# A change to a kernel

A Trainium2 kernel in Tile. Each change is traced through the code before it is run; then its result is given, and at the end why.

## The inputs

From the reference program:

~~~python
D_MODEL = 1024
BATCH = 1
SEQ = 512
DEPTH = 1
CHUNK = 64
CONV_CH = D_MODEL
CONV_WIDTH = 31
SG_WIDTH = D_MODEL
SG_HEADS = 8
SG_HEAD_DIM = SG_WIDTH // SG_HEADS
SG_BLOCK = 128
N_GROUPS = 4
EXPERTS_PER_GROUP = 8
N_EXPERTS = N_GROUPS * EXPERTS_PER_GROUP
TOP_K = 2
D_EXPERT = D_MODEL // 2
EXPERT_BLOCK = 256
IN_COLS = 2 * CONV_CH + 2 * SG_WIDTH + 2 * D_MODEL
EPS = 1e-6
kernel_name = "hybrid_conformer_gmlp_hmoe_block"
_drawn_inputs = setup_inputs
def setup_inputs(seed: int = 0) -> dict:
    key = jax.random.key(seed)
    ks = jax.random.split(key, 28)
    L, D = DEPTH, D_MODEL
    nrm = lambda k, shape, s: jax.random.normal(k, shape, jnp.float32) * s
    return {
        "x": nrm(ks[0], (BATCH, SEQ, D), 1.0),
        "norm_mix_g": 1.0 + nrm(ks[1], (L, D), 0.02),
        "w_in": nrm(ks[2], (L, D, IN_COLS), D ** -0.5),
        "b_in": nrm(ks[3], (L, IN_COLS), 0.02),
        "conv_w": nrm(ks[4], (L, CONV_WIDTH, CONV_CH), CONV_WIDTH ** -0.5),
        "conv_b": nrm(ks[5], (L, CONV_CH), 0.02),
        "conv_ln_g": 1.0 + nrm(ks[6], (L, CONV_CH), 0.02),
        "conv_ln_b": nrm(ks[7], (L, CONV_CH), 0.02),
        "w_conv_out": nrm(ks[8], (L, CONV_CH, D), CONV_CH ** -0.5),
        "b_conv_out": nrm(ks[9], (L, D), 0.02),
        "sg_ln_g": 1.0 + nrm(ks[10], (L, SG_WIDTH), 0.02),
        "sg_ln_b": nrm(ks[11], (L, SG_WIDTH), 0.02),
        "w_sg": nrm(ks[12], (L, SG_HEADS, SG_BLOCK, SG_BLOCK), SG_BLOCK ** -0.5),
        "b_sg": 1.0 + nrm(ks[13], (L, SG_HEADS, SG_BLOCK), 0.02),
        "w_sg_out": nrm(ks[14], (L, SG_WIDTH, D), SG_WIDTH ** -0.5),
        "b_sg_out": nrm(ks[15], (L, D), 0.02),
        "w_out": nrm(ks[16], (L, D, D), D ** -0.5),
        "b_out": nrm(ks[17], (L, D), 0.02),
        "norm_ffn_g": 1.0 + nrm(ks[18], (L, D), 0.02),
        "w_router_group": nrm(ks[19], (L, D, N_GROUPS), D ** -0.5),
        "b_router_group": nrm(ks[20], (L, N_GROUPS), 0.01),
        "w_router_expert": nrm(ks[21], (L, D, N_EXPERTS), D ** -0.5),
        "b_router_expert": nrm(ks[22], (L, N_EXPERTS), 0.01),
        "w_expert_gate": nrm(ks[23], (L, N_EXPERTS, D, D_EXPERT), D ** -0.5),
        "w_expert_up": nrm(ks[24], (L, N_EXPERTS, D, D_EXPERT), D ** -0.5),
        "w_expert_down": nrm(ks[25], (L, N_EXPERTS, D_EXPERT, D), D_EXPERT ** -0.5),
        "norm_final_g": 1.0 + nrm(ks[26], (D,), 0.02),
    }
def setup_inputs(seed=0):
    import zlib
    import numpy as np
    out = dict(_drawn_inputs(seed))
    spreads = {}
    factors = {'conv_ln_g': 17.69,
     'conv_ln_b': 19.413,
     'b_conv_out': 13.057,
     'sg_ln_g': 23.862,
     'sg_ln_b': 22.137,
     'b_sg': 21.276,
     'b_router_group': 34.952,
     'b_router_expert': 23.284,
     'norm_final_g': 7.834,
     'conv_b': 2.85,
     'b_sg_out': 8.0,
     'b_out': 7.282,
     'norm_ffn_g': 6.158}
    for name, (base, spread) in spreads.items():
        noise = np.random.default_rng([zlib.crc32(name.encode()), seed]).standard_normal(out[name].shape)
        drawn = base * np.exp(spread * noise) if base else spread * noise
        out[name] = __import__('jax').numpy.asarray(drawn.astype(out[name].dtype))
    for name, factor in factors.items():
        out[name] = (out[name] * factor).astype(out[name].dtype)
    return out
~~~

## The kernel

This version passes the check below. Parts that the changes do not touch are left out, as marked.

~~~python
from contextlib import ExitStack
import numpy as np
import concourse.bass as bass
import concourse.tile as tile
from concourse import mybir
F32 = mybir.dt.float32
FR = mybir.dt.float32r
I32 = mybir.dt.int32
F16 = mybir.dt.float16
AF = mybir.ActivationFunctionType
ALU = mybir.AluOpType
AX = mybir.AxisListType
PSUM = bass.MemoryType.PSUM
DRAM = bass.MemoryType.DRAM
# ... lines 15 to 24 stand in the diff
EPS = 1e-6
PAD = CW - 1
BIG = 1.0e30
(V_BA1, V_BA2, V_BU, V_BGB, V_BGA, V_BCO, V_BSO, V_CB, V_CG, V_CBB, V_SG, V_SB) = range(12)
R_GM, R_BV, R_GF, R_BO, R_GN, R_BS, R_BR = (0, 1024, 2048, 3072, 4096, 5120, 6144)
ROWS = 6144 + 36
def pack(x, norm_mix_g, w_in, b_in, conv_w, conv_b, conv_ln_g, conv_ln_b, w_conv_out, b_conv_out,
         sg_ln_g, sg_ln_b, w_sg, b_sg, w_sg_out, b_sg_out, w_out, b_out, norm_ffn_g,
         w_router_group, b_router_group, w_router_expert, b_router_expert,
         w_expert_gate, w_expert_up, w_expert_down, norm_final_g):
# ... lines 35 to 47 left out
    for s, w in ((5, wso), (4, wco)):
        for j in range(4):
            ch.append(chunk(win[s, 2 * j], win[s, 2 * j + 1]))
            ch.append(chunk(w[2 * j], w[2 * j + 1]))
# ... lines 52 to 62 left out
    rows = np.concatenate([a["norm_mix_g"][0], bi[3].reshape(-1), a["norm_ffn_g"][0], a["b_out"][0],
# ... lines 64 to 66 left out
    gu = np.stack([a["w_expert_gate"][0], a["w_expert_up"][0]], axis=1).reshape(NE, 2, 2, 4, 128, DE)
# ... lines 68 to 70 left out
    return {"x": a["x"][0], "wmix": np.stack(ch), "cst": cst, "rows": rows, "wsg": wsg, "wexp": wexp}
def body(tc, nc, d, out, dbg=None):
    es = ExitStack()
    pe, act, dve, pool, sp = nc.tensor, nc.scalar, nc.vector, nc.gpsimd, nc.sync
    dbg = dbg or {}
    x, wmix, cst, rows, wsg, wexp = (d[k] for k in ("x", "wmix", "cst", "rows", "wsg", "wexp"))
    def mk(name, bufs=1, **k):
        return es.enter_context(tc.tile_pool(name=name, bufs=bufs, **k))
    keep = mk("keep")
    mp, mq = ExitStack(), ExitStack()
    big = mq.enter_context(tc.tile_pool(name="big", bufs=6))
    wsp = mq.enter_context(tc.tile_pool(name="wsp", bufs=3))
    stg = mq.enter_context(tc.tile_pool(name="stg", bufs=2))
    tmp = mp.enter_context(tc.tile_pool(name="tmp", bufs=2, side="right"))
    ddr = mk("ddr", space=DRAM)
    es.enter_context(tc.manual_schedule())
    h2d = ddr.tile([T, D], F32, name="h2d")
    yd = ddr.tile([2 * T, D], F32, name="yd")
    yo = ddr.tile([2 * T, D], F32, name="yo")
    ident = keep.tile([128, 128], F32, name="ident")
    cs = keep.tile([128, CN + KT * 36], F32, name="cs")
    eps = keep.tile([128, 1], F32, name="eps")
# ... lines 93 to 96 left out
    def rowb(c0, n):
        return bass.AP(tensor=rows.tensor, offset=rows.offset + c0, ap=[[0, 128], [1, n]])
    def rsqrt(dst, v, tmp, scale=1.0):
        act.activation(dst, v, AF.Sqrt, bias=eps, scale=scale)
        newton(dst, v, tmp, scale)
# ... lines 102 to 109 left out
    def acc():
        return ps.tile([128, 512], F32, name="acc", tag="acc")
# ... lines 112 to 123 left out
    def stage(i):
        if i < NCH:
            F[i] = stg.tile([128, 2048], F32, name=f"f{i}", tag="f")
            sp.dma_start(F[i], wmix[i])
# ... lines 128 to 171 left out
    kre, kce, hf01 = (keep.tile([128, n], F32, name=q) for q, n in (("kre", NE), ("kce", 2), ("hf01", 1)))
# ... lines 173 to 185 left out
    qt4 = keep.tile([128, 1], F32, name="qt4")
# ... lines 187 to 190 left out
    for hf in range(2):
        pe.matmul(gp[hf], ones[:1], gr[:, hf * 512:hf * 512 + 512], start=True, stop=True)
    sel = keep.tile([128, 32], F32, name="sel")
# ... lines 194 to 206 left out
    hT = pair("hT")
# ... lines 208 to 215 left out
    def head_s(b, hs=(0, 1)):
        for hf in hs:
            xx = xs[:, b, hf * 512:hf * 512 + 512]
            dve.scalar_tensor_tensor(xx, xx, st[:, NB + b:NB + b + 1], gp[hf], ALU.mult, ALU.mult)
    def head_b(b, mid=None):
        for hf in range(2):
# ... lines 222 to 247 left out
        sp.dma_start(gfp, bass.AP(tensor=rows.tensor, offset=rows.offset + R_GF, ap=[[1, 128], [128, 8]]))
# ... lines 249 to 258 left out
        for hf in range(2):
# ... lines 260 to 299 left out
        bg.append([tap(t) for t in range(CW)])
# ... lines 301 to 306 left out
    def mm_tok(p, hi, lo, mv, b, kh, ks=range(4)):
        n = 3 * ks[0]
        bs = slice(b * 128, (b + 1) * 128)
# ... lines 310 to 316 left out
    def unit_a(i):
# ... lines 318 to 320 left out
        if i == 0:
            def part(b, n, w, m):
                bs = slice(b * 256, (b + 1) * 256)
# ... lines 324 to 526 left out
    m1 = es.enter_context(tc.tile_pool(name="m1", bufs=1, side="right", reuse_waits="tile"))
    X2 = keep.tile([128, NB, D], F32, name="X2", tag="X")
# ... lines 529 to 538 left out
    def kt_(shape, name, dt=F32):
        n = int(np.prod(shape)) * (1 if dt == F16 else 2)
        c = cused[0]
        if c + n > 2 * CN:
            return keep.tile([128] + shape, dt, name=name)
        cused[0] += n
        v = cs[:, c // 2:(c + n) // 2]
        v = v if dt == F32 else v.bitcast(dt)
        names = "abcd"[:len(shape)]
        return v.rearrange(f"p ({' '.join(names)}) -> p {' '.join(names)}", **dict(zip(names, shape)))
# ... lines 549 to 560 left out
    first = {}
    def out_mm(c, kh, b, ks=range(4)):
# ... lines 563 to 567 left out
        if kh and ks[-1] == 3:
            xx = X2[:, b, c * 512:(c + 1) * 512]
            dve.tensor_tensor(xx, p, xx, ALU.add)
            act.activation(p, xx, AF.Square, accum_out=ss[:, b, c:c + 1])
    xTs = {}
    def out_tr(c, b):
        p = aux()
        for k in range(4):
            pe.transpose(p[:, k * 128:(k + 1) * 128], X2[:, b, (4 * c + k) * 128:(4 * c + k + 1) * 128], ident)
        xTs[c, b] = xT = m1.tile([128, 512], F32, name="x2T", tag=("xh", "xl")[(b + c) % 2])
        act.activation(xT, p, AF.Copy)
    def out_logits(c, b):
        xT = xTs[c, b]
        for k in range(4):
            pe.matmul(lgp[:, b * 36:b * 36 + 36], xT[:, k * 128:(k + 1) * 128], wr[:, 4 * c + k],
                      start=(c, b, k) == (0, 0, 0), stop=c == 1 and k == 3, skip_group_check=True)
    def scratch(b):
# ... lines 585 to 587 left out
        oh = scr[:, o + 256:o + 384].bitcast(F16).rearrange("p (j e) -> p j e", j=2)
        return t, ov, oh
    def route_norm(b):
        bs = slice(b, b + 1)
        dve.tensor_reduce(sr[:, 0, bs], ss[:, b], AX.X, ALU.add)
        rsqrt(sr[:, 1, bs], sr[:, 0, bs], sr[:, 2, bs], 1.0 / D)
    def route_sel(b):
        bs = slice(b, b + 1)
        t, ov, oh = scratch(b)
        lg = LG[:, b]
        dve.scalar_tensor_tensor(lg, lgp[:, b * 36:b * 36 + 36], sr[:, 1, bs], brb, ALU.mult, ALU.add)
        gl, el = lg[:, :NG], lg[:, NG:].rearrange("p (g e) -> p g e", g=NG)
        dve.tensor_reduce(gmx[:, bs], gl, AX.X, ALU.max)
        k4, km = t[0][:, :NG], t[0][:, 8:9]
        dve.scalar_tensor_tensor(k4, gl, gmx[:, bs], desc[:, :NG], ALU.is_equal, ALU.mult)
# ... lines 603 to 618 left out
    def route_rank(b):
        t, ov, oh = scratch(b)
        p = acc()
# ... lines 622 to 627 left out
        for j in range(2):
            r = rk[:, j * NB + b:j * NB + b + 1]
            dve.scalar_tensor_tensor(t[3], A[:, j, b], 1.0, p[:, :NE], ALU.mult, ALU.mult, accum_out=r)
        for j in range(2):
            r = rk[:, j * NB + b:j * NB + b + 1]
            dve.tensor_scalar(oh[:, j], slot, r, None, ALU.is_equal)
    def route_tab(b):
        t, ov, oh = scratch(b)
        for j in range(2):
            pe.matmul(tab[:, :NS], oh[:, j], ov[:, j, :NS], start=b + j == 0, stop=b + j == NB, skip_group_check=True)
            pe.matmul(tabT, ov[:, j], oh[:, j], start=False, stop=b + j == NB, skip_group_check=True)
    def h2_out(b):
        h2[b] = m1.tile([128, D], F32, name=f"h2{b}", tag="ysb", bufs=2)
        act.activation(h2[b], X2[:, b], AF.Copy, scale=sr[:, 1, b:b + 1])
        pool.dma_start(h2d[b * 128:(b + 1) * 128], h2[b])
    todo = {}
    def at(t, f, *v):
        todo.setdefault(t, []).append((f, v))
# ... lines 646 to 665 left out
            split(35, 1024)
        for f, v in todo.get(t, ()):
            f(*v)
    mq.close()
    m2 = es.enter_context(tc.tile_pool(name="m2", bufs=1, reuse_waits="tile"))
    cap = [64] * NS + [min(128 if r < NBIG else 64 if r < NMID else 32, 2 * T // (r - NS + 1)) for r in range(NS, NE)]
    order, left = list(range(NS)), {"b": list(range(NS, NBIG)), "s": list(range(NBIG, NMID)), "t": list(range(NMID, NE))}
    for c in ORDER:
        order.append(left[c].pop(0))
    rows_ = lambda r: 64 if r < NS else 128 if r < NBIG else 64 if r < NMID else 32
# ... lines 676 to 683 stand in the diff
    W, EV, nld = {}, {}, [0]
    rot, tag_of = list(SLOTS[:-1]), {}
    def wtile(k, t=None):
        if t is None:
            if k == NSLOT + 10:
                rot.insert(0, SLOTS[-1])
            t = rot.pop(0)
            if k >= len(loads) or loads[k][0] != "late":
                rot.append(t)
# ... lines 693 to 697 left out
    pads = [m2.tile([128, DE], F32, name=f"pad{q}", tag=q) for q in ("sg", "h")]
    for q in ("hh", "hl"):
        m2.tile([128, DE], F32, name=f"room{q}", tag=q)
    W0.update({k: wtile(k, SLOTS[k]) for k in lay if SLOTS[k] >= 7})
    inflight, scattered = [], []
    after = mybir.DependencyInfo(mybir.DependencyClass.Sync, mybir.DependencyReason.DATA)
    def throttle(ins):
        inflight.append(ins)
        if len(inflight) > DEEP:
            tc.add_manual_dep(ins.ins, inflight[-1 - DEEP].ins.name, after, reason="loads in turn")
    def piece():
        k = nld[0]
        if k >= len(loads) or (loads[k][0] == "Y" and not scattered):
            return
        nld[0] += 1
        n, q = loads[k]
        W[n, q] = W0.pop(k) if k in W0 else wtile(k)
# ... lines 715 to 717 left out
        if n == "Y":
            Y = W[n, q].rearrange("p (b c) -> p b c", b=NB)
            sp.dma_start(Y, yd[q * T:q * T + T].rearrange("(b p) c -> p b c", p=128))
            return
        r = order[n]
        if r < NS:
            throttle(sp.dma_start(W[n, q], wexp[r, q]))
# ... lines 725 to 731 left out
        for z in range(parts):
            zs = slice(z * step, (z + 1) * step)
            src = wexp[bass.ds(EV[r], 1), q].rearrange("o p (h k) -> p (o h) k", h=1 if q == 2 else 2)
            ins = sp.dma_start(v(W[n, q])[:, :, zs], src[:, :, zs])
            if z == 0:
                throttle(ins)
    def zero(t):
        act.activation(t, ones[128 - t.shape[0]:, 0:1].to_broadcast(list(t.shape)), AF.Copy, scale=0.0)
    for _ in range(3 * NS):
# ... lines 741 to 744 left out
    def pick(b):
        dve.tensor_tensor(oneh[:, b], slot[:, :64].unsqueeze(1).to_broadcast([128, NP, 64]), bc(rs[:, b], 64), ALU.is_equal)
        dve.tensor_tensor(oneh[:, b], oneh[:, b], bc(ms[:, b], 64), ALU.mult)
    def row_mm(e, b):
        if b == 0:
            px[e] = acc()
        for hf in range(2):
            pe.matmul(px[e][hf * 64:hf * 64 + 64], oneh[:, b, e], X2[:, b, hf * 512:hf * 512 + 512],
                      start=b == 0, stop=b == NB - 1, skip_group_check=True)
        if b == NB - 1:
            act.activation(XG[e][:, :512], px[e], AF.Copy)
# ... lines 756 to 762 left out
    row_mm(0, 0)
    row_mm(0, 1)
# ... lines 765 to 767 left out
    row_mm(0, 2)
    row_mm(0, 3)
    route_tab(NB - 1)
    fill[0] = DE
    def sm(shape):
        n = int(np.prod(shape))
        q = 0 if fill[0] + n <= DE else 1
# ... lines 775 to 780 left out
    def slots(p, n, gi_, si_, o=0):
# ... lines 782 to 784 left out
        dve.tensor_scalar(tb[:, 2], tb[:, 1], float(T), -float(T), ALU.is_ge, ALU.mult)
# ... lines 786 to 789 left out
    gi, si = kt_([NE], "gi", I32), kt_([NE], "si", I32)
    eid = kt_([NE], "eid", I32)
    def gather(n):
        if n >= NE:
            return
        r = order[n]
        m = cap[r]
        pool.indirect_dma_start(out=XG[n % len(XG)][:m], out_offset=None, in_=h2d,
                                in_offset=bass.IndirectOffsetOnAxis(ap=gi[:m, r:r + 1], axis=0),
                                bounds_check=T - 1, oob_is_err=False)
    E, XT = {}, {}
    def x_tr(n):
        if n >= NE:
            return
        m = rows_(order[n])
        if n < NP:
            p = aux()
            for k in range(4):
                pe.transpose(p[:, k * 128:k * 128 + 128], XG[n][:, k * 128:k * 128 + 128], ident)
            XT[n] = xT = m1.tile([128, KT, 64], F32, name="xT", tag=("xh", "xl")[n % 2])
            pv = p.rearrange("p (k h t) -> p h k t", k=4, h=2)
            for hf in range(2):
                dve.tensor_tensor(xT[:, hf * 4:hf * 4 + 4], pv[:, hf], bc(gfp[:, hf * 4:hf * 4 + 4], 64), ALU.mult)
# ... lines 813 to 816 left out
        XT[n] = xT = m1.tile([128, KT, m], F32, name="xT", tag=("xh", "xl")[n % 2])
        nb = max(1, m * KT // 512)
        kb = KT // nb
        for hf in range(nb):
            p = aux()
            for k in range(kb):
                kk = hf * kb + k
                pe.transpose(p[:, k * m:(k + 1) * m], xg[:m, kk * 128:(kk + 1) * 128], ident[:m, :m])
            pv = p[:, :kb * m].rearrange("p (k t) -> p k t", k=kb)
            ks = slice(hf * kb, hf * kb + kb)
            dve.tensor_tensor(xT[:, ks], pv, bc(gfp[:, ks], m), ALU.mult)
        gather(n + len(XG))
    t0 = sm([2, NS])
    dve.tensor_scalar(t0[:, 0], tab[:, :NS], 1.0, -1.0, ALU.max, ALU.add)
    dve.tensor_scalar(t0[:, 1], t0[:, 0], float(T), -float(T), ALU.is_ge, ALU.mult)
    dve.tensor_tensor(gi[:, :NS], t0[:, 0], t0[:, 1], ALU.add)
    pc = acc()
    pe.matmul(pc[:, :NE], ones16, P16[:, NB - 1], start=True, stop=False)
# ... lines 835 to 841 stand in the diff
    kg = sm([NE])
    dve.scalar_tensor_tensor(kg[:NE], krow[:NE], kcol[:NE], ones[:NE, :NE], ALU.is_gt, ALU.mult, accum_out=kr[:NE])
# ... lines 844 to 849 stand in the diff
    tT = sm([3, 64]).rearrange("p a b -> p (a b)").bitcast(F16).rearrange("p (q s) -> p q s", q=3)[:NE]
    act.activation(tT[:, 0], tabT, AF.Copy)
# ... lines 852 to 858 stand in the diff
    pe.matmul(pt[:, NBIG:NMID], tT[:, 1], Pm[:, NBIG:NMID], start=True, stop=True)
    pe.matmul(pt[:, NMID:NE], tT[:, 2], Pm[:, NMID:], start=True, stop=True)
    cc = sm([64]).bitcast(F16)[:NE]
    tb1 = slots(pt[:, :NE], NE, gi[:, NS:], None, NS)
    dve.tensor_copy(si[:, NS:NBIG], tb1[:, NS:NBIG])
    for c0, c1, mul, off in ((0, NS, 2.0, hf01), (NBIG, NMID, 2.0, hf01), (NMID, NE, 4.0, qt4)):
        dve.tensor_scalar(si[:, c0:c1], tb1[:, c0:c1], mul, off, ALU.mult, ALU.add)
    XG += [m1.tile([128, D], F32, name=f"xg{2 + q}", tag=t) for q, t in enumerate(("gfb", "rbo"))]
    for q in (2, 3):
# ... lines 868 to 874 left out
    def up(n, c):
        small, tiny = rows_(order[n]) < 128, order[n] >= NMID
        if c == 0:
            E[n] = {}
            p = E[n]["p"] = acc()
            E[n]["g"], E[n]["u"] = (p[64:128, :256 if tiny else DE], p[:64, :256 if tiny else DE]) if small else (p, acc())
        w = W[n, c].rearrange("p (q k f) -> p q k f", q=2, k=4)
        for kk in range(4):
            kt = c * 4 + kk
            if tiny:
                for i in range(4):
                    f = i % 2 * 256
                    pe.matmul(E[n]["p"][i * 32:i * 32 + 32, :256], XT[n][:, kt], w[:, 1 - i // 2, kk, f:f + 256],
                              start=kt == 0, stop=kt == KT - 1, skip_group_check=True)
                continue
            for q in range(2):
                pe.matmul(E[n]["gu"[q]], XT[n][:, kt], w[:, q, kk], start=kt == 0, stop=kt == KT - 1,
                          skip_group_check=True)
    def glu(n):
        m = max(64, rows_(order[n]))
        fw = 256 if order[n] >= NMID else DE
        s_ = m2.tile([128, DE], F32, name="sg", tag="sg")[:m, :fw]
        act.activation(s_, E[n]["g"], AF.Silu)
        E[n]["h"] = h = m2.tile([128, DE], F32, name="h", tag="h")[:m, :fw]
        if n == NE - 1:
            dve.scalar_tensor_tensor(h, s_, LT["ws"][:m], E[n]["u"], ALU.mult, ALU.mult)
        else:
            dve.tensor_tensor(h, s_, E[n]["u"], ALU.mult)
    def h_tr(n):
        m = max(64, rows_(order[n]))
        nk = 2 if order[n] >= NMID else 4
        p = acc()
        for k in range(nk):
            pe.transpose(p[:, k * m:(k + 1) * m], E[n]["h"][:, k * 128:(k + 1) * 128], ident[:m, :m])
        hh = m2.tile([128, nk, m], F32, name="hh", tag="hh")
        act.activation(hh, p[:, :nk * m].rearrange("p (k t) -> p k t", k=nk), AF.Copy)
        E[n]["hT"] = hh
    ydh = yd.rearrange("t (h c) -> (t h) c", h=2)
    def down_mm(n, y, first=True):
        w = W[n, 2].rearrange("p (k f) -> p k f", k=4)
        for kt in range(4):
            for hf in range(2):
                pe.matmul(y[hf], E[n]["hT"][:, kt], w[:, kt, hf * 512:hf * 512 + 512], start=first and kt == 0,
                          stop=kt == 3, skip_group_check=True)
    ydq = yd.rearrange("t (h c) -> (t h) c", h=4)
    def down_tiny(n):
        r = order[n]
        w = W[n, 2].rearrange("p (k f) -> p k f", k=4)
        p = acc()
        for kt in range(4):
            f = kt // 2 * 32
            for i in range(4):
                pe.matmul(p[i * 32:i * 32 + 32, :256], E[n]["hT"][:, kt % 2, f:f + 32], w[:, kt, i * 256:i * 256 + 256],
                          start=kt == 0, stop=kt == 3, skip_group_check=True)
        ysb = m1.tile([128, 256], F32, name="ysb", tag="ysb", bufs=2)
        act.activation(ysb, p[:, :256], AF.Copy)
        pool.indirect_dma_start(out=ydq, out_offset=bass.IndirectOffsetOnAxis(ap=si[:, r:r + 1], axis=0),
                                in_=ysb, in_offset=None, bounds_check=8 * T - 1, oob_is_err=False)
    def down(n):
        small = rows_(order[n]) < 128
        if order[n] >= NMID:
            down_tiny(n)
            return
        p = acc()
        y = [p[:64], p[64:]] if small else [p, acc()]
        if n >= NE - NLATE:
            late_down(n, y)
            return
        down_mm(n, y)
        ysb = m1.tile([128, 512 if small else D], F32, name="ysb", tag="ysb", bufs=2)
        if small:
            act.activation(ysb, p, AF.Copy)
        else:
            act.activation(ysb[:, :512], y[0], AF.Copy)
            dve.tensor_copy(ysb[:, 512:], y[1])
        r = order[n]
        m = 64 + cap[r] if small else cap[r]
        pool.indirect_dma_start(out=ydh if small else yd,
                                out_offset=bass.IndirectOffsetOnAxis(ap=si[:m, r:r + 1], axis=0),
                                in_=ysb[:m], in_offset=None, bounds_check=(4 if small else 2) * T - 1, oob_is_err=False)
    wt, fs = kt_([4, NB], "wt"), kt_([3, NB], "fs")
# ... lines 956 to 969 stand in the diff
        dve.tensor_tensor(krow, pq[:, NE:2 * NE], capr, ALU.subtract)
        dve.tensor_reduce(mx, krow, AX.X, ALU.max)
        dve.tensor_scalar(over, mx, 0.0, None, ALU.is_gt)
        dve.tensor_tensor(ge, LG[:, :, :NG], bc(gmx, NG), ALU.subtract)
        act.activation(ge, ge, AF.Exp)
        dve.tensor_reduce(gs, ge, AX.X, ALU.add)
        dve.reciprocal(gs, gs)
        dve.tensor_tensor(wt[:, 0], V8[:, :, 1], V8[:, :, 0], ALU.subtract)
        act.activation(wt[:, 0], wt[:, 0], AF.Exp)
        dve.tensor_scalar(wt[:, 1], wt[:, 0], 1.0, None, ALU.add)
# ... lines 980 to 991 stand in the diff
        pool.iota(LT["io"], pattern=[[1, T]], base=0, channel_multiplier=0, allow_small_or_imprecise_dtypes=True)
    def late_rows(j):
        p = aux()
        for b in range(NB):
            dg = LT["tm"][:, b * 128:b * 128 + 128]
            dve.tensor_scalar(dg, ident, wt[:, 2 + j, b:b + 1], None, ALU.mult)
# ... lines 998 to 1005 stand in the diff
        dve.tensor_tensor(oh, oh, tm, ALU.add)
        if last:
            dve.tensor_reduce(LT["ws"], oh, AX.X, ALU.add)
            dve.tensor_scalar(LT["o1"], LT["io"], sv[:, q, 0:1], None, ALU.is_equal)
            dve.scalar_tensor_tensor(LT["o1"], LT["io"], sv[:, q, 1:2], LT["o1"], ALU.is_equal, ALU.add)
            p = aux()
            for b in range(NB):
# ... lines 1013 to 1037 stand in the diff
            pe.matmul(p, ohs[hf][:, b * 128:b * 128 + 128], ys[hf], start=True, stop=True)
            xx = X2[:, b, hf * 512:hf * 512 + 512]
            dve.tensor_tensor(xx, xx, p, ALU.add)
    def y_add(Y, j, bs=range(NB)):
        for b in bs:
            yv = Y[j].rearrange("p (b c) -> p b c", b=NB)[:, b]
            dve.scalar_tensor_tensor(X2[:, b], yv, wt[:, 2 + j, b:b + 1], X2[:, b], ALU.mult, ALU.add)
    def finish_a(O, bs=range(NB)):
        for b in bs:
            act.activation(O[:, b], X2[:, b], AF.Square, accum_out=fs[:, 0, b:b + 1])
    def finish_b(O, bs):
        for b in bs:
            dve.scalar_tensor_tensor(O[:, b], X2[:, b], fs[:, 1, b:b + 1], LT["gnb"], ALU.mult, ALU.mult)
            sp.dma_start(out[b * 128:(b + 1) * 128], O[:, b])
    for _ in range(NSLOT - 3 * NS):
        piece()
    for n in range(NE - 1):
        for c in range(2):
# ... lines 1056 to 1129 stand in the diff
        pool.memset(z, 0.0)
        zero_rows(yo, z)
        fill[:] = [0, 0]
        pads[:] = [m2.tile([128, DE], F32, name=f"opad{q}", tag=q) for q in ("sg", "h")]
        pn = acc()
        for b in range(NB):
            pe.matmul(pn[:NE, :128], S16[:, b], ones16, start=b == 0, stop=b == NB - 1)
        n16 = m2.tile([128, 2, 128], F16, name="n16", tag="hl")
        nv = n16[:NE, 0]
        ce, cd, ov = sm([1])[:NE], sm([NE // 2]).bitcast(F16)[:NE], sm([128])[:NE]
        dve.tensor_scalar(ce, kr[:NE], NBIG - 0.5, 64.0, ALU.is_lt, ALU.mult)
# ... lines 1141 to 1143 left out
        dve.tensor_scalar(t1, kr[:NE], NS - 0.5, -64.0, ALU.is_lt, ALU.mult)
        dve.tensor_tensor(ce, ce, t1, ALU.add)
        dve.tensor_scalar(ce, ce, 32.0, None, ALU.add)
        dve.tensor_scalar(cd, ident[:NE, :NE], ce, None, ALU.mult)
# ... lines 1148 to 1151 left out
        pb = acc()
# ... lines 1153 to 1159 left out
        pa = m1.tile([128, NOV, NE], F32, name="pa", tag="xh")
        dve.tensor_tensor(pa[:, :8], Aq, capb.unsqueeze(1).to_broadcast([128, 8, NE]), ALU.mult)
# ... lines 1162 to 1168 left out
        dve.tensor_tensor(pa[:, :8], Aq, base[:, :NE].unsqueeze(1).to_broadcast([128, 8, NE]), ALU.mult)
# ... lines 1170 to 1173 left out
        oh2 = m1.tile([128, 8, 128], F16, name="oh2", tag="xl")
        dve.tensor_tensor(oh2, slot.unsqueeze(1).to_broadcast([128, 8, 128]), bc(rm, 128), ALU.is_equal)
        ov2 = n16[:, 1, :8 * NOV].rearrange("p (q i) -> p q i", q=8)
        o2 = sm([8, NOV])
        dve.tensor_tensor(o2, i8.unsqueeze(1).to_broadcast([128, 8, NOV]), bc(ob, NOV), ALU.is_equal)
        dve.tensor_tensor(ov2, o2, bc(vali, NOV), ALU.mult)
        p2 = acc()
        for q in range(8):
            pe.matmul(p2[:, :NOV], oh2[:, q], ov2[:, q], start=q == 0, stop=q == 7)
        gi2, si2 = kt_([NOV], "gi2", I32), kt_([NOV], "si2", I32)
        slots(p2[:, :NOV], NOV, gi2, si2)
        ei = sm([NOV])
        dve.tensor_tensor(pa, base[:, 1:].unsqueeze(1).to_broadcast([128, NOV, NE]), bc(i8, NE), ALU.is_le)
        dve.tensor_reduce(ei, pa, AX.X, ALU.add)
        dve.tensor_scalar(ei, ei, float(NE - 1), None, ALU.min)
        wi, wf, p1 = kt_([3, NOV], "wi", I32), sm([NOV]), sm([1])
# ... lines 1190 to 1194 left out
        NR = NE * 384
        def wload(t, q, i):
            pool.indirect_dma_start(out=t, out_offset=None, in_=wrows,
                                    in_offset=bass.IndirectOffsetOnAxis(ap=wi[:, q, i:i + 1], axis=0),
                                    bounds_check=NR - 1, oob_is_err=False)
        for i in range(NOV):
# ... lines 1201 to 1204 left out
            pool.indirect_dma_start(out=xg, out_offset=None, in_=h2d,
                                    in_offset=bass.IndirectOffsetOnAxis(ap=gi2[:, i:i + 1], axis=0),
                                    bounds_check=T - 1, oob_is_err=False)
            xT = m1.tile([128, KT, 128], F32, name="xTo", tag="xh")
            for hf in range(2):
                p = aux()
                for k in range(4):
                    kk = hf * 4 + k
                    pe.transpose(p[:, k * 128:(k + 1) * 128], xg[:, kk * 128:(kk + 1) * 128], ident)
                ks = slice(hf * 4, hf * 4 + 4)
                dve.tensor_tensor(xT[:, ks], p.rearrange("p (k t) -> p k t", k=4), bc(gfp[:, ks], 128), ALU.mult)
            pg = [acc(), acc()]
# ... lines 1217 to 1220 left out
            h = m2.tile([128, DE], F32, name="ho", tag="h")
            act.activation(h, pg[0], AF.Silu)
            dve.tensor_tensor(h, h, pg[1], ALU.mult)
            p = acc()
            for k in range(4):
                pe.transpose(p[:, k * 128:(k + 1) * 128], h[:, k * 128:(k + 1) * 128], ident)
            hT_ = m2.tile([128, 4, 128], F32, name="hTo", tag="hl")
            dve.tensor_copy(hT_.rearrange("p k t -> p (k t)"), p)
            ysb = m1.tile([128, D], F32, name="yso", tag="ysb", bufs=2)
            wv = wp[2].rearrange("p (k f) -> p k f", k=4)
            for hf in range(2):
                y = acc()
                for k in range(4):
                    pe.matmul(y, hT_[:, k], wv[:, k, hf * 512:hf * 512 + 512], start=k == 0, stop=k == 3)
                act.activation(ysb[:, hf * 512:hf * 512 + 512], y, AF.Copy)
            pool.indirect_dma_start(out=yo, out_offset=bass.IndirectOffsetOnAxis(ap=si2[:, i:i + 1], axis=0),
# ... lines 1237 to 1267 left out
~~~

## The check

Each version is built for the chip and then run in the instruction-level simulator with its race detector on. The run must end, and the outputs must be finite and agree with the reference within bounds. A version can fail by a data race, a semaphore race, a deadlock, NaN or inf, wrong values, a read of memory that it has not written, or a refusal by the build. The simulator fills memory that was never written with NaN and refuses most reads of bytes that still belong to an earlier tile. Tile gives a tile its slot at its first write; tiles of one tag take their slots in the order in which the code first writes them, while other ready work may be reordered; a deadlock over slots is found when the kernel is built.

## Change 1, to the kernel above

~~~diff
--- before.py
+++ after.py
@@ -15,10 +15,10 @@
 T, D, NB, KT, H, CW = 512, 1024, 4, 8, 8, 31
 NE, NG, EPG, DE = 32, 4, 8, 512
 NCH = 36
-NS, NBIG, DEEP, NLATE, LATE_AT = 3, 8, 2, 5, -22
+NS, NBIG, DEEP, NLATE, LATE_AT = 3, 8, 2, 3, -16
 NP = 2
 NOV, NMID = 15, 18
-ORDER = "tsb" * 5 + "t" * 8 + "s" * 5 + "t"
+ORDER = "tsb" * 5 + "t" * 9 + "s" * 5
 PJ = (3, 6)
 DJ = [j for j in range(8) if j not in PJ]
 CN = 96 + CW * len(DJ) + 32 * len(PJ)
@@ -676,8 +676,7 @@
     loads = [(0, 0), (0, 1), (1, 0), (1, 1), (0, 2), (2, 0), (2, 1), (1, 2), (2, 2), (3, 0), (3, 1)]
     for n in range(4, NE):
         loads += [(n, 0), (n, 1), (n - 1, 2)]
-    loads = loads[:-3] + [(NE - 2, 2)] + [(NE - 1, q) for q in range(3)]
-    loads[-7:-7] = [("Y", 0), ("Y", 1)]
+    loads = loads[:-3] + [(NE - 2, 2), ("Y", 0), ("Y", 1)] + [(NE - 1, q) for q in range(3)]
     loads.insert(LATE_AT, ("late", 0))
     SLOTS = (0, 3, 4, 5, 8, 6, 2, 7, 1)
     NSLOT = len(SLOTS)
@@ -835,7 +834,6 @@
     pe.matmul(pc[:, :NE], ones16, S16[:, NB - 1], start=False, stop=True)
     pe.matmul(pc[:NE, 64:65], P16[:, NB - 1], ones16[:, :1], start=False, stop=False, skip_group_check=True)
     pe.matmul(pc[:NE, 64:65], S16[:, NB - 1], ones16[:, :1], start=False, stop=True, skip_group_check=True)
-    row_mm(1, 0)
     krow, kcol, kr, cnt = sm([NE]), sm([1]), kt_([1], "kr"), sm([1])
     dve.tensor_tensor(krow, pc[:, :NE], kre, ALU.add)
     dve.tensor_tensor(kcol[:NE], pc[:NE, 64:65], kce[:NE, 0:1], ALU.add)
@@ -844,6 +842,7 @@
     Pm = sm([NE // 2]).bitcast(F16)[:NE]
     dve.tensor_scalar(Pm, slot[:NE, :NE], kr[:NE], None, ALU.is_equal)
     x_tr(0)
+    row_mm(1, 0)
     pq = acc()
     pe.matmul(pq[:, :NE], ecol, Pm, start=True, stop=True)
     dve.tensor_scalar(eid, pq[:, :NE], -1.0, None, ALU.add)
@@ -852,7 +851,6 @@
     for q in (2, 4):
         dve.tensor_copy(tT[:, q // 2].rearrange("p (a b) -> p a b", a=q),
                         tabT[:, :128 // q].unsqueeze(1).to_broadcast([NE, q, 128 // q]))
-    row_mm(1, 1)
     pt = acc()
     pe.matmul(pt[:, NS:NBIG], tT[:, 0], Pm[:, NS:NBIG], start=True, stop=True)
     pe.matmul(pt[:, :NS], tT[:, 1], Pm[:, :NS], start=True, stop=True)
@@ -956,14 +954,14 @@
     ge, gs = kt_([NB, NG], "ge"), kt_([NB], "gs")
     LT = {"ws": kt_([1], "ws")}
     f1, same = kt_([3], "f1"), m2.tile([128, 128], F32, name="same", tag="hl")
-    sv, so = kt_([3, 2], "sv"), kt_([1], "so", I32)
+    sv, so = kt_([2, 2], "sv"), kt_([1], "so", I32)
     mx, over = kt_([1], "mx"), kt_([1], "over", I32)
     def route_rest():
         for q in range(NLATE):
-            r, h = order[NE - NLATE + q], slice(0, 128) if q == NLATE - 1 else slice(q % 2 * 64, q % 2 * 64 + 64)
+            r, h = order[NE - NLATE + q], (slice(0, 64), slice(64, 128), slice(0, 128))[q]
             dve.tensor_copy(sv[h, q // 2, 0:1], tb1[h, r:r + 1])
         dve.tensor_scalar(sv[:, :, 1], sv[:, :, 0], -float(T), None, ALU.add)
-        dve.tensor_scalar(so, gi[:, order[-1]:order[-1] + 1], 4.0, qt4, ALU.mult, ALU.add)
+        dve.tensor_scalar(so, gi[:, order[-1]:order[-1] + 1], 2.0, hf01, ALU.mult, ALU.add)
         dve.tensor_copy(cnt[:NE], pc[:NE, 64:65])
         dve.tensor_scalar(cc, slot[:NE], 0.0, cnt[:NE], ALU.mult, ALU.add)
         pe.matmul(pq[:, NE:2 * NE], cc, Pm, start=True, stop=True)
@@ -980,12 +978,13 @@
         dve.reciprocal(wt[:, 1], wt[:, 1])
         dve.tensor_tensor(wt[:, 2], wt[:, 1], gs, ALU.mult)
         dve.tensor_tensor(wt[:, 3], wt[:, 2], wt[:, 0], ALU.mult)
-        dve.tensor_copy(same.rearrange("p (q s) -> p q s", q=4), sel.unsqueeze(1).to_broadcast([128, 4, 32]))
+        dve.tensor_tensor(same.rearrange("p (q s) -> p q s", q=2), ident[:, :64].unsqueeze(1).to_broadcast([128, 2, 64]),
+                          ident[:, 64:].unsqueeze(1).to_broadcast([128, 2, 64]), ALU.add)
     def late():
         t = W["late", 0]
         LT["gnb"] = t[:, :D]
         sp.dma_start(LT["gnb"], rowb(R_GN, D))
-        LT["oh"] = t[:, D:2 * D].rearrange("p (q t) -> p q t", q=2)
+        LT["oh"] = t[:, D:D + T]
         LT["wr"] = t[:, 2 * D:3 * D].rearrange("p (j t) -> p j t", j=2)
         LT["io"], LT["tm"] = t[:, 3 * D:3 * D + T], t[:, 3 * D + T:]
         LT["o1"], LT["ot"] = LT["wr"][:, 1], LT["wr"][:, 0, :256].rearrange("p (b s) -> p b s", b=NB)
@@ -998,8 +997,8 @@
             pe.matmul(p[:, b * 128:b * 128 + 128], ones, dg, start=True, stop=True)
         act.activation(LT["wr"][:, j], p, AF.Copy)
     def late_oh(q):
-        last = q == NLATE // 2
-        oh = LT["tm"] if last else LT["oh"][:, q]
+        last = q == 1
+        oh = LT["tm"] if last else LT["oh"]
         tm = LT["o1"] if last else LT["tm"]
         dve.scalar_tensor_tensor(oh, LT["io"], sv[:, q, 0:1], LT["wr"][:, 0], ALU.is_equal, ALU.mult)
         dve.scalar_tensor_tensor(tm, LT["io"], sv[:, q, 1:2], LT["wr"][:, 1], ALU.is_equal, ALU.mult)
@@ -1013,25 +1012,14 @@
                 pe.transpose(p[:, b * 64:b * 64 + 64], LT["o1"][:64, b * 128:b * 128 + 128], ident[:64, :64])
             act.activation(LT["ot"], p[:, :256].rearrange("p (b s) -> p b s", b=NB), AF.Copy)
     def late_down(n, y):
-        q, i = divmod(n - NE + NLATE, 2)
-        if i == 0:
-            LT["c", q] = m1.tile([128, 2, DE], F32, name="yc", tag="ysb", bufs=2)
+        if n == NE - NLATE:
+            LT["c"] = m1.tile([128, 2, DE], F32, name="yc", tag="ysb", bufs=2)
         else:
             y = y[::-1]
         down_mm(n, y)
-        h = slice(i * 64, i * 64 + 64)
-        act.activation(LT["c", q][h, 0], y[0], AF.Copy)
-        act.activation(LT["c", q][h, 1], y[1], AF.Copy)
-    def pair_add(q, bs=range(NB)):
-        for b in bs:
-            late_add([LT["oh"][:, q]] * 2, [LT["c", q][:, hf] for hf in range(2)], b)
-    def last_down(p, first):
-        w = W[NE - 1, 2].rearrange("p (k f) -> p k f", k=4)
-        for kt in range(4):
-            f = kt // 2 * 32
-            for i in range(4):
-                pe.matmul(p[i * 32:i * 32 + 32, :256], E[NE - 1]["hT"][:, kt % 2, f:f + 32], w[:, kt, i * 256:i * 256 + 256],
-                          start=first and kt == 0, stop=kt == 3, skip_group_check=True)
+        h = slice(0, 64) if n == NE - NLATE else slice(64, 128)
+        act.activation(LT["c"][h, 0], y[0], AF.Copy)
+        act.activation(LT["c"][h, 1], y[1], AF.Copy)
     def late_add(ohs, ys, b):
         for hf in range(2):
             p = acc()
@@ -1056,74 +1044,73 @@
             up(n, c)
             piece()
             if n + c == 0:
+                row_mm(1, 1)
                 row_mm(1, 2)
                 row_mm(1, 3)
                 route_rest()
         glu(n)
         x_tr(n + 1)
-        if n == NE - 2:
-            Y = [W["Y", j] for j in range(2)]
-            for b in range(NB):
-                y_add(Y, 0, [b])
-                y_add(Y, 1, [b])
         if n:
             down(n - 1)
-            if n == NE - NLATE:
-                scattered.append(True)
             piece()
+        if n == NE - NLATE:
+            scattered.append(True)
         h_tr(n)
-        if n in (NE - 9, NE - 8):
-            late_rows(n - NE + 9)
-        if n in (NE - 7, NE - 6, NE - 5):
-            late_oh(n - NE + 7)
-        if n in (NE - 3, NE - 2):
-            pair_add(0, (0, 1) if n == NE - 3 else (2, 3))
+        if n in (NE - 7, NE - 6):
+            late_rows(n - NE + 7)
+        if n in (NE - 5, NE - 4):
+            late_oh(n - NE + 5)
     while nld[0] < len(loads):
         piece()
+    Y = [W["Y", j] for j in range(2)]
     O = wtile(nld[0]).rearrange("p (b c) -> p b c", b=NB)
     down(NE - 2)
+    for b in range(NB):
+        y_add(Y, 0, [b])
+        late_add([LT["oh"]] * 2, [LT["c"][:, hf] for hf in range(2)], b)
     act.activation(f1[:, 0:1], eps, AF.Sqrt)
+    up(NE - 1, 0)
+    for hf in range(2):
+        sp.dma_start(LT["tm"][hf * 64:hf * 64 + 64],
+                     bass.AP(tensor=rows.tensor, offset=rows.offset + R_GN + hf * 512, ap=[[0, 64], [1, 512]]))
+    p = acc()
+    y = [p[:64], p[64:]]
+    def late_x(b):
+        for hf in range(2):
+            pe.matmul(y[hf], LT["ot"][:, b], X2[:, b, hf * 512:hf * 512 + 512], start=b == 0, stop=False,
+                      skip_group_check=True)
     for b in range(NB):
-        pair_add(1, (b,))
-        finish_a(O, [b])
-    rsqrt(fs[:, 1], fs[:, 0], fs[:, 2], 1.0 / D)
-    act.activation(f1[:, 0:1], eps, AF.Silu)
-    up(NE - 1, 0)
-    for i in range(4):
-        sp.dma_start(LT["tm"][i * 32:i * 32 + 32, :256],
-                     bass.AP(tensor=rows.tensor, offset=rows.offset + R_GN + i * 256, ap=[[0, 32], [1, 256]]))
-    p = acc()
+        y_add(Y, 1, [b])
+        if b < 3:
+            finish_a(O, [b])
+    rsqrt(fs[:, 1, :3], fs[:, 0, :3], fs[:, 2, :3], 1.0 / D)
+    finish_b(O, (0,))
+    up(NE - 1, 1)
+    glu(NE - 1)
+    finish_a(O, [3])
     for b in range(NB):
-        for i in range(4):
-            pe.matmul(p[i * 32:i * 32 + 32, :256], LT["ot"][:, b, :32], X2[:, b, i * 256:i * 256 + 256], start=b == 0,
-                      stop=False, skip_group_check=True)
-    up(NE - 1, 1)
-    finish_b(O, (0, 1))
-    glu(NE - 1)
+        late_x(b)
     h_tr(NE - 1)
-    finish_b(O, (2, 3))
-    act.activation(f1[:, 0:1], eps, AF.Sqrt)
-    last_down(p, False)
-    o31 = m1.tile([128, 256], F32, name="o31", tag="ysb", bufs=2)
-    act.activation(o31, p[:, :256], AF.Square, accum_out=f1[:, 0:1])
+    finish_b(O, (1, 2))
+    rsqrt(fs[:, 1, 3:], fs[:, 0, 3:], fs[:, 2, 3:], 1.0 / D)
+    finish_b(O, (3,))
+    down_mm(NE - 1, y, False)
+    o31 = m1.tile([128, DE], F32, name="o31", tag="ysb", bufs=2)
+    act.activation(o31, p, AF.Square, accum_out=f1[:, 0:1])
     q = aux()
     pe.matmul(q[:, 0:1], same, f1[:, 0:1], start=True, stop=True)
     rsqrt(f1[:, 1:2], q[:, 0:1], f1[:, 2:3], 1.0 / D)
-    dve.scalar_tensor_tensor(o31, p[:, :256], f1[:, 1:2], LT["tm"][:, :256], ALU.mult, ALU.mult)
-    pool.indirect_dma_start(out=out.rearrange("t (h c) -> (t h) c", h=4),
+    dve.scalar_tensor_tensor(o31, p, f1[:, 1:2], LT["tm"], ALU.mult, ALU.mult)
+    pool.indirect_dma_start(out=out.rearrange("t (h c) -> (t h) c", h=2),
                             out_offset=bass.IndirectOffsetOnAxis(ap=so, axis=0), in_=o31, in_offset=None,
-                            bounds_check=4 * T - 1, oob_is_err=False)
+                            bounds_check=2 * T - 1, oob_is_err=False)
     def overflow():
         p = acc()
-        last_down(p, True)
-        y1 = m1.tile([128, 256], F32, name="y1", tag="ysb", bufs=2)
-        dve.tensor_copy(y1, p[:, :256])
+        down_mm(NE - 1, [p[:64], p[64:]])
+        y1 = m1.tile([128, DE], F32, name="y1", tag="ysb", bufs=2)
+        dve.tensor_copy(y1, p)
         for b in range(NB):
-            for i in range(4):
-                pi, xx = acc()[:, :256], X2[:, b, i * 256:i * 256 + 256]
-                pe.matmul(pi, LT["o1"][i * 32:i * 32 + 32, b * 128:b * 128 + 128], y1[i * 32:i * 32 + 32],
-                          start=True, stop=True)
-                dve.tensor_tensor(xx, xx, pi, ALU.add)
+            late_add([LT["o1"][:64], LT["o1"][64:]], [y1[:64], y1[64:]], b)
         kept = [tag_of[loads.index(q)] for q in (("late", 0), (NE - 1, 2))]
         free = [f"w{t}" for t in SLOTS if f"w{t}" not in kept]
         z = m2.tile([128, DE], F32, name="z", tag=free[0])
~~~

### Trace

1. Hunks in order.
   - Constants: `NLATE` 5→3, `LATE_AT` -22→-16, and `ORDER` now ends in five "s". This touches expert order, late set and weight tags.
   - `loads`: the two "Y" entries move after `(NE - 2, 2)`.
   - `row_mm(1, 0)` moves behind `x_tr(0)` and `row_mm(1, 1)` into trip n=0. This touches the `px[1]` bank and `oneh`.
   - `sv` shrinks to [2,2]; row range `h`, `so` and `same` are redone for halves.
   - `LT["oh"]` becomes one [128,512] view; `late_oh` takes q=0,1.
   - `late_down` uses one `LT["c"]` (tag "ysb"); `pair_add` and `last_down` go.
   - The loop gets new late trips and a moved `scattered`; the tail and the start of `overflow` are rewritten.

2. Order. The classes hold 5 "b" (r 3–7), 10 "s" (r 8–17) and 14 "t" (r 18–31). The new string has 5+9=14 t, 5+5=10 s and 5 b, so every `pop(0)` finds an entry and `order` has 32. Positions 27..31 are r=13..17, all "s". The last expert has 64 rows; its cap is min(64, 1024//15=68)=64.

3. `loads` by index. For n≥4, `(n,0)` is at 3n-1, `(n,1)` at 3n and `(n-1,2)` at 3n+1. The length is 92+6=98; insertion at -16 puts "late" at 82, ahead of `(26,2)`. Then: 83 (26,2), 84 (28,0), 85 (28,1), 86 (27,2), 87 (29,0), 88 (29,1), 89 (28,2), 90 (30,0), 91 (30,1), 92 (29,2), 93 (30,2), 94 Y0, 95 Y1, 96–98 (31,0..2).

4. Does a piece take a slot whose last reader comes later in the code? That could be a slot deadlock. Taking the 9 first loads on `SLOTS` (those lines are partly left out, and unchanged), k=9 takes slot 0 right after `up(0,0)`, and k=19 takes slot 1 from (2,2) after `down(2)`. From k=20 piece k replaces k-9. Trip n issues 8+3n, 9+3n, 10+3n, each right after the reader of the replaced piece.
   - n=24: 82 "late" replaces 73 (23,2), after `down(23)`. Its slot 1 leaves `rot`.
   - n=25: 83, 84, 85 replace (25,0), (25,1), (24,2).
   - n=26: 86, 87, 88 replace (26,0), (26,1), (25,2).
   - n=27: 89, 90, 91 replace (27,0), (27,1), (26,2).
   - n=28: 92 and 93 replace (28,0) and (28,1); 94 is Y0 and returns while `scattered` is empty.
   - n=29: all three calls return.
   - n=30: 94 replaces (27,2), 95 replaces (29,0), 96 replaces (29,1).
   - After the loop: 97 replaces (28,2), 98 replaces (30,0), and `O` takes the slot of 91 (30,1), read by `up(30,1)`.

   Every replaced piece has been read by then. In the other direction, (30,0), (30,1), (29,2) and (30,2) are all issued by n=28, before their readers. No slot cycle follows.

5. Is Y read before the last scatter to `yd`? `down(n)` scatters for n<29, so the last is `down(28)`, in trip 29; `scattered.append(True)` follows it and Y0 goes out in trip 30. The semaphore is Tile's through the `yd` tile. Closed.

6. `row_mm` moves. The `acc()` calls run pc, px[1], pq, pt both before and after, since `x_tr(0)` uses `aux()`. First writes keep that order. `row_mm(1,1)` now runs just ahead of `(1,2)` and `(1,3)`, which already read `oneh` and `X2` there, and `XG[1]` is still written before `x_tr(1)`. Could `oneh[:, 1]` be overwritten in between? Its home line is left out; `fill[0] = DE` sends later `sm` scratch to pad 1, `kt_` regions are disjoint, and `glu(0)` comes after. The printed writes in between name other tiles. Start flags run b=0 to b=3 on disjoint quadrants (0–63, 64–127); the Trainium skill's PSUM page clears has_written bits per bank and 32-partition quadrant, so neither half clears the other.

7. Slot tables. `sv[h, q // 2, 0:1]`: q=0 writes rows 0–63 of column 0 from r=15, q=1 rows 64–127 from r=16, q=2 all of column 1 from r=17. All of `sv` is written before `sv[:, :, 0]` is read. `tT[:, 1]` repeats a 64-slot table twice for r in NBIG..NMID, so rows 64–127 repeat 0–63, as the halves need. `so` = 2·gi + `hf01` for r=17 is the form that `si` uses for these experts. Is an empty slot still out of bounds at the new limit 2T-1? Its value is made in the left-out body of `slots`. A negative gi stays negative after doubling, and gi≥T gives at least 2T, so either kind is rejected as at factor 4.

8. Late sequence. `late()` runs in trip 24; `late_rows` in 25 and 26; `late_oh(0)` in 27, `late_oh(1)` in 28. `wt` and `sv` come from `route_rest` at n=0. `late_oh(1)` overwrites `wr[:, 1]` through `o1` and then `wr[:, 0]` through `ot`, after `late_oh(0)` has used both. Inside it, `wr[:, 0]` is consumed by the first instruction, ahead of the `ot` write. `ws` is written then, before `glu(31)`.

9. `LT["c"]`. `down(29)` (trip 30) writes rows 0–63 of both halves; `down(30)`, with `y` reversed, rows 64–127. Reversed: half 0 accumulates in p[64:], half 1 in p[:64], and copies go to `c[64:,0]`, `c[64:,1]`. `late_add` follows `down(30)`, so no row is unwritten. "ysb" with two buffers: down(27), down(28), yc, o31; o31 waits for the scatter of 28, which waits on nothing later. `y1` follows yc's last read in `late_add`.

10. Tail order on X2. Per b: Y0, late pair, then Y1 in a second loop, then Square for b<3; b=3 is squared after `glu(31)`. `late_x` runs after all updates. `rsqrt` slices [:3] and [3:] cover all four columns, and each `finish_b` follows its own rsqrt: (0,), (1,2), then (3,).

11. Final bank. `p` takes its first write in `late_x(0)`, after E[31]'s bank and before the transpose bank of `h_tr(31)`; call order equals first-write order. Three accumulator banks are live at most, as in the removed tail. `start=b == 0` clears quadrants 0–1 for y[0] and 2–3 for y[1]; `down_mm(NE - 1, y, False)` then adds. All 128×512 are written before the Square. Operands: `ot[:, b]` is [128,64] with 512 moving columns, one bank. `hT` is [128,4,64], as r=17 gives m=64, nk=4.

12. `same` is ident[:, :64]+ident[:, 64:] repeated twice, so column m sums partitions equal to m modulo 64: both halves of one token. Both SBUF inputs start at partition 0, so the quadrant hazard of the Trainium skill's VectorE page does not arise. `tm` receives gain half hf on rows hf·64.., 512 wide, matching `o31`; its earlier readers end in trip 28. Output rows 2·token+half match `h=2`.

13. Is the scatter to `out` ordered behind the plain stores? Both name `out`, and the four stores precede it in the code, so Tile's dependency makes it wait on completion; queue order is not relied on.

14. `overflow`: `o1[:64]` with `y1[:64]` and `o1[64:]` with `y1[64:]` share start partitions, and `down_mm` restarts with kt=0. `kept` becomes w1 and w3, `free` still has seven entries; O sits on w4, second in `free`, where it was third. The tile uses after that are partly left out, so whether `O` is made anew there cannot be traced.

15. Weighing. No fault found in printed lines. The riskiest new access is the load of (31,2) and `O` into slots freed late; it closes by step 4, with `up(30,0)` and `up(30,1)` ahead of both. What remains are the unseen lines in `slots`, `oneh`'s home and the end of `overflow`. The forecast is a pass.

Verdict before the run: it passes the check (chance of passing: 85 in 100).

### Result

The version passed the check.

## Why change 1 passed

A near version read memory that it had not written, or went out of bounds:

~~~text
RuntimeError: Attempt to read data for sbuf tensor sv_3341 (id: 220) accessed memory that's partially uninitialized
~~~

From that version to this one (the hunks that bear on the fault; 10 others are left out):

~~~diff
--- before.py
+++ after.py
@@ -957,12 +955,12 @@
     LT = {"ws": kt_([1], "ws")}
     f1, same = kt_([3], "f1"), m2.tile([128, 128], F32, name="same", tag="hl")
-    sv, so = kt_([3, 2], "sv"), kt_([1], "so", I32)
+    sv, so = kt_([2, 2], "sv"), kt_([1], "so", I32)
     mx, over = kt_([1], "mx"), kt_([1], "over", I32)
     def route_rest():
         for q in range(NLATE):
-            r, h = order[NE - NLATE + q], slice(0, 128) if q == NLATE - 1 else slice(q % 2 * 64, q % 2 * 64 + 64)
+            r, h = order[NE - NLATE + q], (slice(0, 64), slice(64, 128), slice(0, 128))[q]
             dve.tensor_copy(sv[h, q // 2, 0:1], tb1[h, r:r + 1])
         dve.tensor_scalar(sv[:, :, 1], sv[:, :, 0], -float(T), None, ALU.add)
-        dve.tensor_scalar(so, gi[:, order[-1]:order[-1] + 1], 4.0, qt4, ALU.mult, ALU.add)
+        dve.tensor_scalar(so, gi[:, order[-1]:order[-1] + 1], 2.0, hf01, ALU.mult, ALU.add)
         dve.tensor_copy(cnt[:NE], pc[:NE, 64:65])
         dve.tensor_scalar(cc, slot[:NE], 0.0, cnt[:NE], ALU.mult, ALU.add)
~~~

The new late set has `NLATE` = 3, so `route_rest` fills `sv` only in columns `q // 2` = 0, 0, 1. Rows 0–63 and 64–127 of column 0 come from q=0 and q=1, and all 128 rows of column 1 from q=2. The next line reads every column: `dve.tensor_scalar(sv[:, :, 1], sv[:, :, 0], -float(T), None, ALU.add)`. What keeps this right is `kt_([2, 2], "sv")`: the two columns read are the two written.

The near version kept `kt_([3, 2], "sv")`. Its `NLATE` is not printed, but any value from 1 to 4 keeps `q // 2` at 0 or 1, while the old 5 fills all three columns. With 3, as here, the old `h` gives the same rows for q=0, 1 and 2, so column 2 was never written and the `tensor_scalar` read it. The message names `sv_3341` as partially uninitialized, which fits exactly. In the kernel before the change `[3, 2]` was safe because `NLATE` = 5 gives `q // 2` = 0, 0, 1, 1, 2, with the last slice covering all rows of column 2.

The deciding rule, that unwritten memory may as a rule not be read, comes from the message; which column is unwritten comes from the code. In the version that passed, `late_oh` runs only for q=0 and 1; the near version's loop is not printed.

On a chip. No chip run of this version is shown, and a pass in the simulator leaves that open.

The trace in hindsight. The forecast was right. Step 7 decided it: "All of `sv` is written before `sv[:, :, 0]` is read", with the rows and columns of q=0, 1, 2 set out.

Step 4 has one false phrase: "From k=20 piece k replaces k-9". That holds only to k=90; the "late" slot leaves `rot`, so from 91 it is k-8, as the step's own list shows (91 replaces (26,2), piece 83). The result there is unaffected.

Steps 6, 7 and 14 left doubts on left-out lines: `oneh`'s home, the body of `slots`, and the end of `overflow`. The pass shows no failure from them in the checked run; whether that run entered `overflow` is not shown.

To carry over. When a change lowers a count that fills a table through an index such as `q // 2`, recount the columns written against every whole-table read, and check that the allocated shape shrank with it.
